# A change to a kernel

A Trainium2 kernel in raw Bass. Each change is traced through the code before it is run; then its result is given, and at the end why.

## The inputs

From the reference program:

~~~python
D_MODEL = 2048
BATCH = 1
SEQ = 256
DEPTH = 2
GRID_W = 64
CTX_LEN = 256
D_MIX = D_MODEL
D_CONV = D_MIX // 4
D_ATTN = D_MIX // 2
D_POOL = D_MIX // 4
N_HEADS = 8
V_DIM = D_ATTN // N_HEADS
QK_DIM = V_DIM // 2
ATTN_SCALE = QK_DIM ** -0.5
Q_BLOCK = 128
CONV_W = 3
POOL_WINDOWS = (2, 4, 8, 16)
N_POOL_GROUPS = 4
POOL_GROUP = D_POOL // N_POOL_GROUPS
ROPE_THETA = 10000.0
LN_EPS = 1e-5
RMS_EPS = 1e-5
DEEPNORM_ALPHA = (2 * DEPTH) ** 0.25
DEEPNORM_BETA = (8 * DEPTH) ** -0.25
SPLIT_SIZES = (D_CONV, D_CONV, D_CONV, D_CONV, D_ATTN, D_ATTN, D_ATTN, D_ATTN, D_POOL, D_POOL)
SPLIT_POINTS = tuple(int(s) for s in np.cumsum(SPLIT_SIZES)[:-1])
D_IN = sum(SPLIT_SIZES)
ATT_K_OFF = 4 * D_CONV + D_ATTN
ATT_V_END = 4 * D_CONV + 3 * D_ATTN
DEPTH_2 = 1
HEAD_DIM = 128
N_HEADS_MOBA = D_MODEL // (2 * HEAD_DIM)
N_HEADS_FOX = D_MODEL // (2 * HEAD_DIM)
MOBA_WIDTH = N_HEADS_MOBA * HEAD_DIM
FOX_WIDTH = N_HEADS_FOX * HEAD_DIM
MOBA_BLOCK = 256
MOBA_TOPK = 3
def setup_inputs(seed=0):
    out = dict(first_inputs(seed))
    for name, value in second_inputs(seed + 1).items():
        if name != "x":
            out[name + "_2"] = value
    return out
def setup_inputs(seed=0):
    import zlib
    import numpy as np
    out = dict(_drawn_inputs(seed))
    spreads = {}
    factors = {'ctx': 2.933,
     'b_mod': 5.718,
     'lam_q1': 8.0,
     'lam_k1': 8.0,
     'lam_q2': 8.0,
     'lam_k2': 8.0,
     'subln_g': 8.0,
     'pool_scale': 8.0,
     'norm_mix_g_2': 5.645,
     'norm_mlp_g_2': 3.241,
     'norm_final_g_2': 2.764}
    for name, (base, spread) in spreads.items():
        noise = np.random.default_rng([zlib.crc32(name.encode()), seed]).standard_normal(out[name].shape)
        drawn = base * np.exp(spread * noise) if base else spread * noise
        out[name] = __import__('jax').numpy.asarray(drawn.astype(out[name].dtype))
    for name, factor in factors.items():
        out[name] = (out[name] * factor).astype(out[name].dtype)
    return out
~~~

## The kernel

This version passes the check below. Parts that the changes do not touch are left out, as marked.

~~~python
import math
from contextlib import ExitStack
import numpy as np
import concourse.bass as bass
from concourse import mybir
F32 = mybir.dt.float32
F32R = mybir.dt.float32r
ALU = mybir.AluOpType
ACT = mybir.ActivationFunctionType
AX = mybir.AxisListType.X
P = 128
D = 2048
TOK = 256
WIDE = 2 * TOK
# ... lines 15 to 17 left out
QK = 64
# ... lines 19 to 22 left out
DIFF_SCALE = QK ** -0.5
# ... lines 24 to 29 left out
SQUARE = 32
# ... lines 31 to 81 left out
class InOrder:
    def __init__(self, engine, own):
        self.engine, self.own, self.base, self.count, self.last = engine, own, 0, 0, None
    def inc_own(self, instruction):
        instruction.then_inc(self.own, 1)
        self.count += 1
        self.last = (self.own, self.base + self.count)
    def inc(self, instruction, semaphore, value):
        instruction.then_inc(semaphore, 1)
        self.last = (semaphore, value)
    def wait_own(self):
        self.engine.wait_ge(*self.last)
    def enter_loop(self, i, steps):
        self.outer = (self.base, self.count, steps)
        self.base, self.count = self.base + self.count + i * steps, 0
        self.last = (self.own, self.base)
    def leave_loop(self, turns):
        base, count, steps = self.outer
        assert self.count == steps, f"the body takes {self.count} steps, not {steps}"
        self.base, self.count = base, count + turns * steps
        self.last = (self.own, self.base + self.count)
class Unit:
    def __init__(self, first, i=0, per=0, j=0):
# ... lines 105 to 109 left out
        place = weight_place(start)
# ... lines 111 to 113 left out
        self.bank = 0 if start < PAIRS else start % 2
# ... lines 115 to 121 left out
        return self
    def early(self, n):
        return self.fixed is not None and self.fixed < n
def two_blocks(nc, stream, tokens, cond, vectors, lam_in, pool_w, w_forget, rope, squares, tables, final_gain, out):
    ctx = ExitStack()
    with ctx:
        at = [16512]
        def place(name, shape, dtype=F32, offset=None):
            here = at[0] if offset is None else offset
            if offset is None:
                at[0] += -(-4 * int(np.prod(shape)) // 32) * 32
                assert at[0] <= nc.sbuf_usable_end, (name, at[0] - nc.sbuf_usable_end)
            return nc.alloc_sbuf_tensor_at(name, [P, *shape], dtype, offset=here)
        def sem(name):
            return ctx.enter_context(nc.semaphore(name))
        raw = place("raw", [RAW_SLOTS, UNIT])
        w_hi = place("w_hi", [SPLIT_SLOTS, HALF], F32R)
        w_lo = place("w_lo", [SPLIT_SLOTS, HALF], F32R)
        x_at = at[0]
        x = place("x", [KT, 2, WIDE], F32R)
        xs = place("xs", [KT, 2, TOK], F32R, x_at)
        gates = place("gates", [2 * KT, TOK], F32, x_at + 4 * KT * WIDE)
        out2_x = place("out2_x", [2, KT, TOK], F32R, x_at + 4 * KT * WIDE)
        mlp_x = place("mlp_x", [KT, 2, TOK], F32R, x_at)
        hidden = place("hidden", [KT, 2, TOK], F32R, x_at + 4 * KT * WIDE)
        res = place("res", [KT, WIDE])
        z = place("z", [2, WIDE])
# ... lines 149 to 161 stand in the diff
        se = place("se", [WIDE])
        shared_at = at[0]
        conv_in = place("conv_in", [2, TOK + 2])
        pad_a = place("pad_a", [2, TOK + 16])
        pad_b = place("pad_b", [2, TOK + 16])
        rope_sb = place("rope_sb", [2, TOK])
        shared_end = at[0]
        ident = place("ident", [P])
        mean_w = place("mean_w", [P])
        pool_sb = place("pool_sb", [P])
        vec = place("vec", [VEC_WIDTH])
        mod = place("mod", [LAYERS * NMOD, 2])
        cond_sb = place("cond_sb", [KT, 2])
        cond_e = place("cond_e", [KT, 2])
        cond_x = place("cond_x", [KT, SQUARE + 2 * (SHARE - 1)])
        chooser = place("chooser", [2 * SHARE])
        gate_ones = place("gate_ones", [SQUARE + 2 * (SHARE - 1)])
        tiny = place("tiny", [64])
        table_sb = place("table_sb", [5, TOK], F32, shared_at)
        wf_raw = place("wf_raw", [KT, HEADS], F32, shared_at + 5120)
        wf_hi = place("wf_hi", [KT, HEADS], F32R, shared_at + 5632)
        wf_lo = place("wf_lo", [KT, HEADS], F32R, shared_at + 6144)
        log_f = place("log_f", [2], F32, shared_at + 6656)
        cum_f = place("cum_f", [2], F32, shared_at + 6688)
        log_b = place("log_b", [2, P], F32, shared_at + 6848)
        assert shared_at + 6848 + 1024 <= shared_end
        def vcol(name, i):
# ... lines 189 to 248 left out
                return res[:, HEADS + h:HEADS + h + n, P * t:P * (t + 1)]
            return res[:, bass.ds(4 + 2 * h + t // 2, n, step=2), TOK + P * (t % 2):TOK + P * (t % 2 + 1)]
        def v2_rows(c, p, t):
            return res[:, HEADS * c + p, TOK + P * t:TOK + P * (t + 1)]
        banks = [ctx.enter_context(nc.psum_tensor(f"bank{n}", [P, WIDE], F32)) for n in range(8)]
        gemm_bank, att = banks[0:2], banks[2:8]
        v_banks = [[att[2:6], [*att[0:2], gemm_bank[1], att[2]]], [[*att[3:6], gemm_bank[1]], att[0:4]]]
        gate_acc = [work[:, 0, :], work[:, 1, :], a_t[:, 0, :], se[:, :]]
        mean_at = [att[1][:, :], att[2][:, 0:TOK]]
        stats_at = [att[2], att[4]]
        last_stats = rstd_at = att[0]
        v2_banks = [att[4:6], gemm_bank, [att[0], att[2]], att[4:6]]
        raw_full = [sem(f"raw_full{n}") for n in range(RAW_SLOTS)]
        hi_done = sem("hi_done")
        lo_done = sem("lo_done")
        mod_mm = sem("mod_mm")
        gate_used = sem("gate_used")
        gate_sum = sem("gate_sum")
        modz_full = sem("modz_full")
        mod_sum = sem("mod_sum")
        mod_done = sem("mod_done")
        half_used = sem("half_used")
        z_full = sem("z_full")
        z_used = sem("z_used")
        z_sum = sem("z_sum")
        se_full = sem("se_full")
        h_full = sem("h_full")
        h_odd = sem("h_odd")
# ... lines 277 to 283 stand in the diff
        exp_done = sem("exp_done")
        a_full = sem("a_full")
        t_done = sem("t_done")
        at_full = sem("at_full")
        v_out = sem("v_out")
        ot_used = sem("ot_used")
        o_done = sem("o_done")
        ss_full = sem("ss_full")
        rs_full = sem("rs_full")
        o_full = sem("o_full")
        ot_done = sem("ot_done")
        pool_d = sem("pool_d")
        pool_mm = sem("pool_mm")
        pool_w_in = sem("pool_w_in")
        xres_in = [sem(f"xres_in{n}") for n in range(2)]
        pivot_done = sem("pivot_done")
        sum_full = sem("sum_full")
        mu_done = sem("mu_done")
        var_full = sem("var_full")
        cen_done = sem("cen_done")
        csq_full = sem("csq_full")
        csq_used = sem("csq_used")
        sq_full = sem("sq_full")
        sq_used = sem("sq_used")
        lnx_done = sem("lnx_done")
        scaled = sem("scaled")
        mean_full = sem("mean_full")
        most_done = sem("most_done")
# ... lines 312 to 355 left out
        def qk_count(l, h, kind):
            return 2 * (HEADS * l + h) + int(kind == "k") + 1
# ... lines 358 to 360 left out
        def in_slots(l):
            found = []
            for p in range(HEADS // 2):
                for s, (kind, half) in enumerate(IN_SLOTS):
# ... lines 365 to 399 left out
        def _(pool):
            own = InOrder(pool, pool_own)
            own.inc_own(pool.memset(pad_a[:], 0.0))
            def windows(l, g):
# ... lines 404 to 411 left out
                for edge in (slice(0, 8), slice(TOK + 8, TOK + 16)):
# ... lines 413 to 435 left out
                own.inc(pool.tensor_tensor(row, dst[:, 0:n, 8:8 + TOK], row, ALU.subtract), pool_d, done + 1)
# ... lines 437 to 482 left out
        def _(act):
# ... lines 484 to 487 left out
            def round_half(unit, g):
# ... lines 489 to 492 left out
                own.inc(act.activation(w_hi[:, 2 * unit.parity + g, :],
                                          raw[:, unit.slot, g * HALF:(g + 1) * HALF], ACT.Copy),
                           hi_done, 2 * unit.number + g + 1)
            def take(unit, gain=None):
# ... lines 497 to 501 left out
                source = gemm_bank[unit.bank]
                if gain is None:
                    last = act.activation(z[:, unit.bank, :], source[:, :], ACT.Copy)
                else:
                    for s in range(2):
                        cols = slice(TOK * s, TOK * (s + 1))
                        last = act.activation(z[:, unit.bank, cols], source[:, cols], ACT.Copy,
# ... lines 509 to 513 left out
            def take_v(l, group, rows, used):
                act.wait_ge(half_used, used)
                for t in rows:
                    bank = v_banks[l][group][t]
                    if group == 0:
                        last = act.activation(v_heads(l, 0, 4, t), bank[:, :].rearrange("p (h d) -> p h d", h=4), ACT.Copy)
                    else:
                        for n in range(2):
                            last = act.activation(v_heads(l, 4 + 2 * n, 2, t),
                                                  bank[:, TOK * n:TOK * (n + 1)].rearrange("p (h d) -> p h d", h=2), ACT.Copy)
# ... lines 524 to 541 left out
            def slot(unit, gate=None, wide=True, after=None, last=False, gain=None, between=None, late=False, chain=None,
                     target=None):
# ... lines 544 to 550 left out
                if gate is not None:
                    if wide:
# ... lines 553 to 555 left out
                    t = WIDE if wide else TOK
                    own.inc(act.activation(se[:, 0:t] if target is None else target, z[:, unit.bank, 0:t], ACT.Tanh, scale=0.5),
# ... lines 558 to 562 left out
            def take_mod(turn, b, row):
                act.wait_ge(mod_mm, mods_before(turn + 1))
                t = 2 * P if turn < KT else WIDE
                own.inc(act.activation(z[:, row, 0:t], gemm_bank[b][:, 0:t], ACT.Copy), modz_full, turn + 1)
            def round_even(k):
# ... lines 568 to 570 left out
                for s in range(2):
                    cols = slice(TOK * s, TOK * (s + 1))
                    last = act.activation(h_tmp[0][:, cols], res[:, k, cols], ACT.Identity,
# ... lines 574 to 576 left out
                act.activation(x[:, k, 0, :], h_tmp[0], ACT.Copy).then_inc(xhi_done, 1)
            act.wait_ge(cond_in, 16)
            act.activation(cond_e[:], cond_sb[:], ACT.Exp, scale=-1.0).then_inc(cond_exp, 1)
            for k in range(KT):
# ... lines 581 to 588 left out
                else:
                    act.wait_ge(h_odd, k // 2 + 1)
                    act.activation(x[:, k, 0, :], h_tmp[1], ACT.Copy).then_inc(xhi_done, 1)
# ... lines 592 to 596 left out
            def softmax(count, t_list):
                for n, t in enumerate(t_list):
                    act.wait_ge(top_done, count + n + 1)
# ... lines 600 to 602 left out
                    own.inc(last, exp_done, count + n + 1)
            def scores(t, m):
                return att[2 * t + m][:, :] if t < 2 else att[4 + m][:, TOK * (t - 2):TOK * (t - 1)]
            def late_tile(k):
                act.activation(x_late[:, k, 0, :], res[:, LATE[k], TOK:WIDE], ACT.Copy).then_inc(xhi_done, 1)
# ... lines 608 to 616 left out
                late_tile(15)
            def layer_in(l):
                n_tiles = 4 if l == 0 else 2
                for unit, s, kind, p, half, wide in in_slots(l):
                    h = 2 * p + half
                    gate = {"ag": half, "cg": 2, "pg": 3}.get(kind)
                    if gate is not None:
                        gate = 16 * l + 4 * p + gate
                    early = l == 1 and kind in ("cg", "pg")
                    def chain():
                        if kind in ("cu", "cg"):
                            n = 3 if l == 0 else 2
                            head = 2 * p + int(kind == "cg")
                            for c in range(n):
                                act.wait_ge(t_done, t_banks(l, head) + c + 1)
                                own.inc(act.activation(a_t[:, c, :], att[c][:, :], ACT.Copy),
                                           at_full, t_banks(l, head) + c + 1)
                        elif s in (5, 10):
                            head = 2 * p + int(s == 10)
                            act.wait_ge(o_done, 8 * l + head + 1)
                            for t in range(n_tiles):
                                if t:
                                    own.wait_own()
                                squares = act.activation(junk, att[3][:, P * t:P * (t + 1)], ACT.Square,
                                                         accum_out=o_ss[:, t:t + 1])
                                if t < n_tiles - 1:
                                    own.inc_own(squares)
                            own.inc(squares, ss_full, 8 * l + head + 1)
# ... lines 645 to 653 stand in the diff
                            take_mod(KT + (unit.fixed - PAIRED) // 16, 1, 1)
                        if kind == "ag":
                            softmax(tiles(l, h), range(n_tiles))
                        elif not early:
                            chain()
                        if l == 0 and p == 3 and s in (8, 10):
                            y_tile(wide_tile(int(s == 10)), int(s == 10), slice(0, WIDE))
                        if l == 1 and p == 3 and 7 <= s <= 10:
                            if s == 7:
                                act.wait_ge(ot_used, 8 + 6)
                                act.wait_ge(z_used, unit.taken - 7)
                            for k in range(3 * s - 21, 3 * s - 18):
                                late_tile(k)
                    if l == 0 and (unit.fixed - PAIRED) % 16 == 15 and s != 3:
                        take_mod(KT + (unit.fixed - PAIRED) // 16, 1, 1)
                    def rest_of_operand():
                        if l == 1:
                            round_half(unit.ahead(2), 0)
                            last_tiles(unit)
                            return
                        act.wait_ge(lo_done, 2 * W_OUT0 + 1)
                        for k in range(WIDE_FIRST, KT):
                            if k == 13:
                                act.wait_ge(y_all, 1)
                            y_tile(wide_tile(k), k, slice(0, WIDE))
                        round_half(unit.ahead(2), 1)
                    slot(unit, gate=gate, wide=wide, after=after, chain=chain if early else None,
# ... lines 681 to 711 left out
            def norm(l, t):
                square(l, KT - 1, 1)
                if l == 0:
                    act.wait_ge(gate_sum, 1)
                    act.wait_ge(z_used, taken_before(W_IN1))
                    own.inc(act.activation(z[:, 1, :], gemm_bank[0][:, :], ACT.Copy), modz_full, TURNS + 1)
                for k in range(KT):
                    act.wait_ge(scaled, 16 * l + k + 1)
                    if l == 0:
# ... lines 721 to 723 left out
                        for s in range(2):
                            cols = slice(TOK * s, TOK * (s + 1))
                            last = act.activation(h[:, cols], res[:, k, cols], ACT.Identity,
# ... lines 727 to 729 left out
                        act.activation(x[:, k, 0, :], h, ACT.Copy).then_inc(xhi_done, 1)
# ... lines 731 to 734 left out
                    else:
# ... lines 736 to 738 left out
                        act.activation(xs[:, k, 0, :], r, ACT.Copy, scale=vcol("norm_mix_g", k)).then_inc(xhi_done, 1)
# ... lines 740 to 746 left out
            def y_tile(target, k, cols):
                act.activation(target[:, 0, 0:cols.stop - cols.start], res[:, k, cols], ACT.Copy).then_inc(xhi_done, 1)
# ... lines 749 to 757 left out
            act.activation(wf_hi[:], wf_raw[:], ACT.Copy).then_inc(f_hi, 1)
# ... lines 759 to 765 left out
            def take_v2(group):
                act.wait_ge(half_used, 2 * (W_IN2 + (7 if group < 2 else 4 * group + 3)) + 2)
                for t in range(2):
                    own.inc(act.activation(res[:, 4 * group:4 * group + 4, TOK + P * t:TOK + P * (t + 1)],
                                              v2_banks[group][t][:, :].rearrange("p (h d) -> p h d", h=4), ACT.Copy,
# ... lines 771 to 781 left out
            def softmax2(p, kind):
                count = TILES1 + 2 * p + kind
                act.wait_ge(top_done, count + 1)
                for t in range(2):
                    keys = P * (t + 1)
                    last = act.activation(work[:, 2 * kind + t, 0:keys], work[:, 2 * kind + t, 0:keys], ACT.Exp,
                                          bias=top_s[:, 2 * kind + t:2 * kind + t + 1], scale=HEAD_SCALE,
                                          accum_out=sums[:, 2 * kind + t:2 * kind + t + 1])
                own.inc(last, exp_done, count + 1)
            for p in range(HEADS):
                for s, kind in enumerate(IN2_SLOTS):
                    unit = Unit(W_IN2 + V_UNITS2 + SLOTS2 * p + s)
                    def after():
                        if kind in ("ga0", "gb0"):
                            c = int(kind == "gb0")
                            act.wait_ge(t_done, TBANKS1 + 2 * p + c + 1)
                            own.inc(act.activation(a_t[:, c, 0:3 * P], att[2][:, 0:3 * P], ACT.Copy),
# ... lines 799 to 802 left out
                        if p == HEADS - 1 and k is not None:
                            y_tile(proj_tile(k), k, slice(TOK, WIDE))
                    def rest_of_operand():
                        act.wait_ge(lo_done, 2 * W_PROJ)
                        for k in range(PROJ_FIRST, KT):
                            if k == KT - 1:
                                act.wait_ge(y_all, 2)
                            y_tile(proj_tile(k), k, slice(TOK, WIDE))
                        round_half(unit.ahead(2), 1)
                    gate = 32 + 4 * p + s - 4 if s >= 4 else None
                    target = gates[:, KT * int(kind[1] == "b") + 2 * p + s % 2, :] if s >= 4 else None
                    slot(unit, gate=gate, wide=False, after=after, target=target,
                         between=rest_of_operand if p == HEADS - 1 and kind == "gb1" else None)
            with act.Fori(0, 4) as i:
                own.enter_loop(i, 0)
                for j in range(4):
# ... lines 819 to 822 left out
                    act.activation(z_b[:, j % 2, :], att[j % 2][:, :], ACT.Copy, scale=0.5)
                    own.inc(act.activation(z[:, j % 2, :], gemm_bank[j % 2][:, :], ACT.Copy, scale=0.5),
# ... lines 825 to 827 left out
                    act.activation(out2_x[:, 0, 4 * i + j, :], res[:, 4 * i + j, TOK:WIDE], ACT.Copy).then_inc(xhi_done, 1)
                own.leave_loop(4)
            with act.Fori(0, 4) as i:
                own.enter_loop(i, 0)
                for j in range(4):
                    unit = Unit(W_OUT2, i, 4, j)
                    k = 4 * i + j
                    def after():
                        act.wait_ge(h_full, k + 1)
                        act.activation(mlp_x[:, k, 0, :], h_tmp[j % 2][:, 0:TOK], ACT.Copy).then_inc(xhi_done, 1)
# ... lines 838 to 841 left out
            def up(first, c):
                with act.Fori(0, 4) as i:
                    own.enter_loop(i, 0)
                    for j in range(4):
                        unit = Unit(first, i, 4, j).taken_as(taken_before(W_MLP) + 16 * c + 4 * i + j)
                        k = 4 * i + j
                        def after():
                            act.wait_ge(h_full, 16 + 16 * c + k + 1)
                            act.activation(hidden[:, k, 0, :], h_tmp[0][:, 0:TOK], ACT.Copy).then_inc(xhi_done, 1)
                            if c == 0 and j % 2:
                                m = 2 * i + j // 2
                                act.wait_ge(turned, m + 1)
                                act.activation(res[:, bass.ds(m, 2, step=8), TOK:WIDE], halves(att[4 + j // 2][:, :]), ACT.Copy)\
# ... lines 855 to 867 left out
            def scale_out(t, pieces, full):
                act.wait_ge(token_done, t + 1)
                for n in pieces:
                    act.activation(by_token(t, n), by_token(t, n), ACT.Copy, scale=token_rstd[:, t:t + 1])\
# ... lines 872 to 896 left out
        def _(dve):
# ... lines 898 to 914 left out
            def rest_half(unit, g):
                dve.wait_ge(hi_done, 2 * unit.number + g + 1)
                n = 2 * unit.parity + g
                own.inc(dve.tensor_tensor(w_lo[:, n, :], raw[:, unit.slot, g * HALF:(g + 1) * HALF],
                                             w_hi[:, n, :].bitcast(F32), ALU.subtract),
                           lo_done, 2 * unit.number + g + 1)
            def slot(unit, epilogue, before=None, after=None, last=False, between=None, late=False, tail=None, apart=False):
# ... lines 922 to 929 left out
                own.inc(epilogue(z[:, unit.bank, :]), z_used, unit.taken + 1)
# ... lines 931 to 975 left out
            def modulation(turn, b, places):
                dve.wait_ge(mod_sum, turn + 1)
                sums_at = gemm_bank[b][:, 0:8 * SHARE].rearrange("p (c g s) -> p g c s", c=4, s=2)
                for m, first, n, c, width in places:
                    for s in range(2):
                        target = mod[:, m:m + width * n, s].rearrange("p (g c) -> p g c", g=n)
                        bias = vec[:, VEC_COLS["b_mod"] + m:VEC_COLS["b_mod"] + m + width * n]
                        last = dve.tensor_tensor(target, sums_at[:, first:first + n, c:c + width, s],
                                                 bias.rearrange("p (g c) -> p g c", g=n), ALU.add)
                own.inc(last, mod_done, turn + 1)
            def rest_tile(n, k, source, target, t):
                dve.wait_ge(xhi_done, 16 * n + k + 1)
                own.inc(dve.tensor_tensor(target[:, 1, 0:t], source, target[:, 0, 0:t].bitcast(F32),
                                             ALU.subtract), x_full, 16 * n + k + 1)
            def rest_x(n, k, source, target, t):
                rest_tile(n, k, source, target[:, k], t)
# ... lines 992 to 1001 left out
            for k in range(KT):
# ... lines 1003 to 1005 left out
                if k % 2:
# ... lines 1007 to 1010 left out
                    for s in range(2):
                        cols = slice(TOK * s, TOK * (s + 1))
                        last = dve.tensor_scalar(h_tmp[1][:, cols], res[:, k, cols], mod[:, KT + k, s:s + 1],
# ... lines 1014 to 1031 left out
            for l in range(LAYERS):
                tt(tiny[:, 4 * l + 2:4 * l + 3], tiny[:, 4 * l + 1:4 * l + 2], tiny[:, 4 * l:4 * l + 1], ALU.subtract)
# ... lines 1034 to 1040 left out
            def layer_in(l):
                n_tiles = 4 if l == 0 else 2
                ycols = slice(0, WIDE) if l == 0 else slice(TOK, WIDE)
                t_y = ycols.stop - ycols.start
                nseq = t_y // TOK
                def seq(ap):
                    return ap.rearrange("p (n t) -> p n t", t=TOK)
                for unit, s, kind, p, half, wide in in_slots(l):
                    h = 2 * p + half
                    gate = {"ag": half, "cg": 2, "pg": 3}.get(kind)
                    if gate is not None:
                        gate = 16 * l + 4 * p + gate
                    def twice_silu(zz):
                        dve.wait_ge(se_full, gate + 1)
                        stt(se[:, 0:t_y], se[:, 0:t_y], 1.0, zz, ALU.add, ALU.mult)
                    def scale_output():
                        hh = 8 * l + 2 * p + int(s == 10)
                        dve.wait_ge(rs_full, hh + 1)
                        for t in range(n_tiles):
                            last = dve.tensor_scalar(o_sb[:, P * t:P * (t + 1)], att[3][:, P * t:P * (t + 1)],
                                                     o_rs[:, t:t + 1], None, ALU.mult)
                        own.inc(last, o_full, hh + 1)
                    def epilogue(zz):
                        if not wide:
                            ins = dve.tensor_tensor(zz[:, 0:TOK], zz[:, 0:TOK], zz[:, TOK:WIDE], ALU.add)
                            if gate is None:
                                own.inc_own(ins)
                            else:
                                own.inc(ins, z_sum, gate - 16 + 1)
# ... lines 1070 to 1089 stand in the diff
                        if kind == "cu":
                            return dve.tensor_copy(res[:, 4 * p + 2, ycols], zt)
                        y = res[:, 4 * p + 2, ycols]
                        if kind == "cc":
                            tt(conv_in[:, 0:nseq, 1:TOK + 1], seq(zt), seq(y), ALU.mult)
                            own.wait_own()
                            w = [vcol("conv_w", 12 * l + 4 * c + p) for c in range(3)]
                            ts(seq(y), conv_in[:, 0:nseq, 0:TOK], w[0], ALU.mult)
                            own.wait_own()
                            stt(seq(y), conv_in[:, 0:nseq, 1:TOK + 1], w[1], seq(y), ALU.mult, ALU.add)
                            own.wait_own()
                            return stt_i(seq(y), conv_in[:, 0:nseq, 2:TOK + 2], w[2], seq(y), ALU.mult, ALU.add)
                        if kind == "cb":
                            return dve.tensor_tensor(y, y, zt, ALU.mult)
                        if kind == "cg":
                            twice_silu(zt)
                            own.wait_own()
                            return stt_i(y, se[:, 0:t_y], 0.5, y, ALU.mult, ALU.mult)
                        y = res[:, 4 * p + 3, ycols]
                        if kind == "pu":
                            return dve.tensor_copy(y, zt)
                        if l == 1:
                            scale_output()
                        twice_silu(zt)
                        dve.wait_ge(pool_mm, 4 * l + p + 1)
                        own.wait_own()
                        return stt_i(y, att[5][:, 0:t_y], vcol("pool_scale", 4 * l + p), se[:, 0:t_y],
                                     ALU.mult, ALU.mult)
                    def before():
                        if s in (3, 8):
                            h = 2 * p + int(s == 8)
                            for t in range(n_tiles):
# ... lines 1122 to 1129 left out
                    def after():
                        if kind == "ag":
                            for group in ((0,), (1,), (2, 3))[:n_tiles - 1 if l == 0 else 2]:
                                dve.wait_ge(s_done, tiles(l, h) + group[-1] + 1)
# ... lines 1134 to 1174 left out
            def residual(l, k, b, loaded):
                def epilogue(zz):
                    if l == 0:
                        dve.wait_ge(xres_in[b], 16 * loaded)
                        return stt_i(res[:, k, :], x_res[b], ALPHA, zz, ALU.mult, ALU.add)
                    tt(zz[:, 0:TOK], zz[:, 0:TOK], zz[:, TOK:WIDE], ALU.add)
                    own.wait_own()
                    r = res[:, k, 0:TOK]
                    return stt_i(r, zz[:, 0:TOK], mod[:, NMOD + 2 * KT + k, 0:1], r, ALU.mult, ALU.add)
# ... lines 1184 to 1227 left out
            def add(k):
                def epilogue(zz):
                    tt(zz[:, 0:TOK], zz[:, 0:TOK], zz[:, TOK:WIDE], ALU.add)
                    own.wait_own()
                    r = res[:, k, 0:TOK]
                    return dve.tensor_tensor(r, r, zz[:, 0:TOK], ALU.add)
                return epilogue
            def finish_rsqrt(t, eps, n, variance=att[1], target=rstd):
# ... lines 1236 to 1242 left out
                tt(target[:, 0:t], rstd[:, 0:t], newton[:, 0:t], ALU.mult)
                own.wait_own()
            def norm(l, t):
# ... lines 1246 to 1256 left out
                own.inc(stt_i(norm_var[:, 0:n], square_cols, LN_EPS, norm_var[:, 0:n], ALU.add, ALU.subtract), var_full, l + 1)
                own.inc(dve.memset(tiny[:, 62:63], 0.0), csq_used, 16 * l + KT)
                def minus(k):
                    tt(res[:, k, 0:t], res[:, k, 0:t], mean, ALU.subtract)
                def rest(k):
# ... lines 1262 to 1265 left out
                    own.inc(stt_i(xs[:, k, 1, :], res[:, k, 0:TOK], vcol("norm_mix_g", k),
                                  xs[:, k, 0, :].bitcast(F32), ALU.mult, ALU.subtract), x_full, 16 * 4 + k + 1)
# ... lines 1268 to 1325 left out
            own.inc(dve.tensor_tensor(wf_lo[:], wf_raw[:], wf_hi[:].bitcast(F32), ALU.subtract), f_lo, 1)
            norm(1, TOK)
            finish_rsqrt(TOK, RMS_EPS, 2, target=rms_mix)
# ... lines 1329 to 1346 left out
            own.inc(dve.tensor_tensor(log_rows, log_rows, gate_rows, ALU.subtract), f_full, 1)
# ... lines 1348 to 1357 left out
            for p in range(HEADS):
                for s, kind in enumerate(IN2_SLOTS):
# ... lines 1360 to 1362 left out
                    def epilogue(zz):
                        zt = zz[:, 0:TOK]
                        cols = slice(TOK * c, TOK * (c + 1))
                        tt(zt, zt, zz[:, TOK:WIDE], ALU.add)
                        own.wait_own()
                        if kind[0] in "qk":
                            target = q_t if kind[0] == "q" else k_t
                            return dve.tensor_tensor(target[:, cols], zt, rms_mix, ALU.mult)
# ... lines 1371 to 1396 left out
                    def after():
                        if kind in ("qb", "ga0"):
                            c = int(kind == "ga0")
                            count = TILES1 + 2 * p + c
                            dve.wait_ge(s_done, count + 1)
                            dve.wait_ge(o_done, HEADS1 + 2 * p)
                            for t in range(2):
                                keys = P * (t + 1)
                                w = work[:, 2 * c + t, 0:keys]
                                sc = att[c][:, TOK * t:TOK * t + keys]
                                if c == 0:
                                    stt(w, table_sb[:, t, 0:keys], vcol("slope", p), sc, ALU.mult, ALU.add)
                                else:
                                    stt(w, sc, cum_f[:, t:t + 1], table_sb[:, 2 + t, 0:keys], ALU.add, ALU.add)
# ... lines 1411 to 1415 left out
                            own.inc(dve.tensor_scalar(top_s[:, 2 * c:2 * c + 2], top[:, 2 * c:2 * c + 2],
                                                         -HEAD_SCALE, None, ALU.mult), top_done, count + 1)
# ... lines 1418 to 1432 left out
            with dve.Fori(0, 4) as i:
                own.enter_loop(i, STEPS["proj"])
                for j in range(4):
                    unit = Unit(W_PROJ, i, 4, j)
                    k = 4 * i + j
                    def epilogue(zz):
                        zb = z_b[:, j % 2, :]
                        tt(zz[:, 0:TOK], zz[:, 0:TOK], zz[:, TOK:WIDE], ALU.add)
                        tt(zb[:, 0:TOK], zb[:, 0:TOK], zb[:, TOK:WIDE], ALU.add)
                        own.wait_own()
                        stt(zz[:, 0:TOK], gates[:, k, :], 1.0, zz[:, 0:TOK], ALU.add, ALU.mult)
                        stt(zb[:, 0:TOK], gates[:, KT + k, :], 1.0, zb[:, 0:TOK], ALU.add, ALU.mult)
                        own.wait_own()
                        return dve.tensor_tensor(res[:, k, TOK:WIDE], zz[:, 0:TOK], zb[:, 0:TOK], ALU.add)
# ... lines 1447 to 1486 left out
            for c in range(4):
                def up(unit, k):
                    def epilogue(zz):
                        tt(zz[:, 0:TOK], zz[:, 0:TOK], zz[:, TOK:WIDE], ALU.add)
                        own.wait_own()
                        stt(h_tmp[0][:, 0:TOK], zz[:, 0:TOK], 0.0, zz[:, 0:TOK], ALU.max, ALU.mult)
# ... lines 1493 to 1564 left out
        def _(pe):
            def product(unit, mode, phase, operand, halfway=None):
                bank = gemm_bank[unit.bank]
                tile = operand if callable(operand) else lambda k: operand[:, k]
                for g in range(2):
# ... lines 1570 to 1584 left out
                    if mode == "wide":
                        for kk in range(KT // 2):
# ... lines 1587 to 1591 left out
                            pe.matmul(bank[:, :], hi, tile(k)[:, 0, :], start=k == 0, stop=False)
                            pe.matmul(bank[:, :], hi, tile(k)[:, 1, :], start=False, stop=False)
                            ins = pe.matmul(bank[:, :], lo, tile(k)[:, 0, :], start=False, stop=k == KT - 1)
                    else:
                        apart = mode == "pair"
                        b = att[unit.bank] if apart and g == 1 else bank
# ... lines 1598 to 1607 left out
            def value_half(unit, g, begin, to, phase, operand, ready=None, also=None, rows_of=None):
                pe.wait_ge(lo_done, 2 * unit.number + g + 1)
                n = 2 * unit.parity + g
                for kk in range(2):
# ... lines 1612 to 1614 left out
                    if k == 0 and phase and ready is None:
                        pe.wait_ge(xhi_done, 16 * phase + 1)
                        for t, bank in enumerate(to):
                            rows = slice(P * t, P * (t + 1))
                            pe.matmul(bank[:, :], operand[:, k, 0, rows], hi, start=True, stop=False)
                            pe.matmul(bank[:, :], operand[:, k, 0, rows], lo, start=False, stop=False)
                        pe.wait_ge(x_full, 16 * phase + 1)
                        for t, bank in enumerate(to):
                            pe.matmul(bank[:, :], operand[:, k, 1, P * t:P * (t + 1)], hi, start=False, stop=False)
# ... lines 1624 to 1629 left out
                    for t, bank in enumerate(to):
# ... lines 1631 to 1634 left out
                        rows = slice(P * t, P * (t + 1))
                        pe.matmul(bank[:, :], operand[:, k, 0, rows], hi, start=k == 0, stop=False)
                        pe.matmul(bank[:, :], operand[:, k, 0, rows], lo, start=False, stop=False)
                        ins = pe.matmul(bank[:, :], operand[:, k, 1, rows], hi, start=False, stop=k == KT - 1)
                ins.then_inc(half_used, 1)
            def mod_product(u, b):
                place, q = mod_place(u), u % 4
                turn, group, first, end = mod_rows(u)
                window = slice(2 * (SHARE - 1 - group), 2 * (SHARE - 1 - group) + SQUARE)
                pe.wait_ge(raw_full[place % RAW_SLOTS], 16 * (place // RAW_SLOTS + 1))
                for j in range(4):
                    rows = slice(SQUARE * j, SQUARE * (j + 1))
                    ins = pe.matmul(gemm_bank[b][rows, :], cond_x[:, 4 * q + j, window],
                                    raw[:, place % RAW_SLOTS, WIDE * j:WIDE * (j + 1)], start=u == first, stop=u == end)
                ins.then_inc(mod_mm, 1)
            def mod_early(u):
                place, side = mod_place(u), u % 2
                pe.wait_ge(raw_full[place % RAW_SLOTS], 16 * (place // RAW_SLOTS + 1))
                for n in range(KT):
                    rows = slice(SQUARE * (n % 4), SQUARE * (n % 4 + 1))
                    ins = pe.matmul(gemm_bank[0][rows, P * side:P * (side + 1)],
# ... lines 1656 to 1676 left out
            def stay_awake(bank, count):
                for n in range(count):
                    pe.matmul(bank[0:SQUARE, 0:TOK], cond_x[:, 0, 0:SQUARE], cond_rows[:, 0:TOK], start=True, stop=True)
            cond_rows = cond_x.rearrange("p k f -> p (k f)")
            def value_tile(k, group, rows_of):
# ... lines 1682 to 1686 left out
                for t in rows_of:
                    bank, rows = v_banks[0][group][t], slice(P * t, P * (t + 1))
                    pe.matmul(bank[:, :], x[:, k, 0, rows], hi, start=k == 0, stop=False)
                    pe.matmul(bank[:, :], x[:, k, 0, rows], lo, start=False, stop=False)
                    ins = pe.matmul(bank[:, :], x[:, k, 1, rows], hi, start=False, stop=k == KT - 1)
# ... lines 1692 to 1719 left out
                        for g in range(2):
                            value_half(Unit(8 + kq), g, 4 * kq + 2 * g, v_banks[0][1], 0, x, rows_of=range(3, 4))
                    return
                for kq in range(4):
                    for g in range(2):
                        value_half(Unit(first + kq), g, 4 * kq + 2 * g, v_banks[1][0], 2, x)
                def ready(t):
                    if t >= 2:
                        pe.wait_ge(v_out, 8 * l + t - 1)
                for kq in range(4):
                    unit = Unit(first + 4 + kq)
                    for g in range(2):
                        value_half(unit, g, 4 * kq + 2 * g, v_banks[l][1], 2 * l, x, ready)
            def turn_output(l, h):
                pe.wait_ge(o_full, 8 * l + h + 1)
                for t in range(4 if l == 0 else 2):
                    ins = pe.transpose(att[4][:, P * t:P * (t + 1)], o_sb[:, P * t:P * (t + 1)], ident[:])
                ins.then_inc(ot_done, 1)
            def layer_in(l):
                n_tiles = 4 if l == 0 else 2
                ycols = slice(0, WIDE) if l == 0 else slice(TOK, WIDE)
                values(l)
                for unit, s, kind, p, half, wide in in_slots(l):
                    halfway = mod_beside(unit.fixed) if l == 0 else None
                    product(unit, "wide" if wide else "narrow", 2 * l, x, halfway)
                    if kind == "ag":
                        h = 2 * p + half
# ... lines 1747 to 1760 stand in the diff
                        for t in range(2):
                            pe.wait_ge(a_full, tiles(l, h) + t + 1)
                            for c in range(4):
                                ins = pe.transpose(att[t][:, P * c:P * (c + 1)], probs(t, 0)[:, P * c:P * (c + 1)],
                                                   ident[:])
                            ins.then_inc(t_done, 1)
                        if l == 0:
                            pe.wait_ge(a_full, tiles(l, h) + 4)
                            for t in range(2, 4):
                                for c in range(2):
                                    n = 2 * (t - 2) + c
                                    ins = pe.transpose(att[2][:, P * n:P * (n + 1)], probs(t, 0)[:, P * c:P * (c + 1)],
                                                       ident[:])
                            ins.then_inc(t_done, 1)
                        if s == 9:
                            pe.wait_ge(pool_w_in, 64 * l + 16 * p + 16)
                            pe.wait_ge(pool_d, 4 * l + p + 1)
                            pe.wait_ge(exp_done, tiles(l, h) + n_tiles)
                            pe.matmul(att[5][:, 0:ycols.stop - ycols.start], pool_sb[:, :],
                                      res[:, 4 * p + 3, ycols], start=True, stop=True).then_inc(pool_mm, 1)
                    elif s in (5, 10):
                        h = 2 * p + int(s == 10)
                        pe.wait_ge(at_full, t_banks(l, h) + (3 if l == 0 else 2))
                        for t in range(n_tiles):
                            o = att[3][:, P * t:P * (t + 1)]
                            n_keys = 4 if t < 2 else 2
                            for c in range(n_keys):
# ... lines 1788 to 1803 left out
            def means(l, t):
                pe.wait_ge(sum_full, l + 1)
                n = t // P
                def columns(bank, w, source):
                    for b in range(n):
                        ins = pe.matmul(bank[:, w * n + b:w * n + b + 1], source[:, P * b:P * (b + 1)], mean_w[:, 0:1],
# ... lines 1810 to 1821 left out
                if l == 0:
                    pe.wait_ge(gate_used, KT)
                    pe.wait_ge(z_full, Unit(W_OUT0 + 14).taken + 1)
                    for g in range(SHARE):
                        window = slice(2 * (SHARE - 1 - g), 2 * (SHARE - 1 - g) + SQUARE)
# ... lines 1827 to 1841 left out
            for k in range(KT):
                unit = Unit(W_OUT0 + k)
                product(unit, "wide", 1, wide_tile)
# ... lines 1845 to 1876 left out
            for p in range(HEADS):
                for s, kind in enumerate(IN2_SLOTS):
# ... lines 1879 to 1895 left out
                    if kind in ("ga0", "gb0"):
                        c = int(kind == "gb0")
                        pe.wait_ge(a_full, TILES1 + 2 * p + c + 1)
                        for n, (t, kb) in enumerate(((0, 0), (1, 0), (1, 1))):
# ... lines 1900 to 1902 left out
                    if kind in ("qb", "ga0"):
# ... lines 1904 to 1907 left out
                        for t in range(2):
                            keys = P * (t + 1)
                            o = att[c][:, TOK * t:TOK * t + keys]
                            q = q_t[:, TOK * c + P * t:TOK * c + P * (t + 1)]
                            ins = pe.matmul(o, q, k_t[:, TOK * c:TOK * c + keys], start=True, stop=c == 0)
                            if c == 1:
                                ins = pe.matmul(o, log_b[:, 0, :], table_sb[:, 4, 0:keys], start=False, stop=t == 0)
# ... lines 1915 to 1917 left out
                        ins.then_inc(s_done, 1)
# ... lines 1919 to 1941 left out
            def by_tokens(c, unit, q, b, tokens=range(2)):
                for g in range(2):
                    pe.wait_ge(lo_done, 2 * unit.number + g + 1)
                    n = 2 * (unit.parity) + g
                    for kk in range(2):
# ... lines 1947 to 1950 left out
                        for t in tokens:
                            bank = att[2 + 2 * b + t]
                            h_hi = hidden[:, k, 0, P * t:P * (t + 1)]
                            pe.matmul(bank[:, :], h_hi, hi, start=k == 0, stop=False)
                            pe.matmul(bank[:, :], h_hi, lo, start=False, stop=False)
                            ins = pe.matmul(bank[:, :], hidden[:, k, 1, P * t:P * (t + 1)], hi, start=False, stop=k == KT - 1)
# ... lines 1957 to 2041 left out
def shape_tables():
    n = QK // 4
# ... lines 2044 to 2061 left out
    for g, w in enumerate(WINDOWS):
# ... lines 2063 to 2099 left out
~~~

## The check

Each version is built for the chip and then run in the instruction-level simulator with its race detector on. The run must end, and the outputs must be finite and agree with the reference within bounds. A version can fail by a data race, a semaphore race, a deadlock, NaN or inf, wrong values, a read of memory that it has not written, or a refusal by the build. The simulator fills memory that was never written with NaN and refuses most reads of bytes that still belong to an earlier tile.

## Change 1, to the kernel above

~~~diff
--- before.py
+++ after.py
@@ -149,13 +149,14 @@
         q_at = at[0]
         q_t = place("q_t", [WIDE])
         k_t = place("k_t", [WIDE])
-        qk_hi = place("qk_hi", [2, WIDE], F32R, q_at)
+        q_x = place("q_x", [2, TOK], F32R, q_at)
+        context_q, context_k = (place(f"context_{n}", [TOK], F32, q_at + 8 * TOK + 4 * TOK * i) for i, n in enumerate("qk"))
         v_last = place("v_last", [2, WIDE])
         gain_sb = place("gain_sb", [D], F32, q_at)
         wide_first = place("wide_first", [2, 2, WIDE], F32R, q_at)
         work_at = at[0]
         work = place("work", [6, WIDE])
-        qk_lo = place("qk_lo", [2, WIDE], F32R, work_at + 16 * WIDE)
+        k_x = place("k_x", [2, WIDE], F32R, work_at + 16 * WIDE)
         proj_first = [place(f"proj_first{n}", [2, 2, TOK], F32R, here)
                       for n, here in enumerate((q_at + 4 * D // 2, work_at + 16 * WIDE, q_at))]
         a_t = place("a_t", [3, WIDE])
@@ -277,7 +278,7 @@
         xhi_done = sem("xhi_done")
         x_full = sem("x_full")
         y_all = sem("y_all")
-        turned_pairs = sem("turned_pairs")
+        qk_ready = sem("qk_ready")
         qk_rounded = sem("qk_rounded")
         s_done = sem("s_done")
         top_done = sem("top_done")
@@ -645,9 +646,11 @@
                     def after():
                         if kind in ("q", "k"):
                             count = qk_count(l, h, kind)
-                            t = WIDE if wide else TOK
-                            act.wait_ge(turned_pairs, count)
-                            own.inc(act.activation(qk_hi[:, int(kind == "k"), 0:t], z[:, unit.bank, 0:t], ACT.Copy),
+                            rounded = q_x[:, 0, :] if kind == "q" else k_x[:, 0, :]
+                            act.wait_ge(qk_ready, count)
+                            if l == 0:
+                                act.activation((context_q if kind == "q" else context_k)[:], z[:, unit.bank, TOK:WIDE], ACT.Copy)
+                            own.inc(act.activation(rounded, z[:, unit.bank, 0:TOK if kind == "q" else WIDE], ACT.Copy),
                                        qk_rounded, count)
                         if l == 0 and kind == "ag" and (unit.fixed - PAIRED) % 16 == 14:
                             act.wait_ge(z_used, unit.taken + 1)
@@ -1070,20 +1073,18 @@
                             own.wait_own()
                         zt = zz[:, 0:t_y]
                         if kind in ("q", "k"):
-                            count, part = qk_count(l, h, kind), int(kind == "k")
-                            t = WIDE if wide else TOK
+                            count = qk_count(l, h, kind)
+                            target, cols = (q_x, slice(0, TOK)) if kind == "q" else (k_x, slice(0, WIDE))
                             own.inc_own(dve.stream_shuffle(se[:, 0:TOK], zz[:, 0:TOK],
                                                         [(n + 16) % 32 for n in range(32)]))
                             own.wait_own()
                             tt(zz[:, 0:TOK], zz[:, 0:TOK], rope_sb[:, 0, :], ALU.mult)
                             tt(se[:, 0:TOK], se[:, 0:TOK], rope_sb[:, 1, :], ALU.mult)
                             own.wait_own()
-                            own.inc(dve.tensor_tensor(zz[:, 0:TOK], zz[:, 0:TOK], se[:, 0:TOK], ALU.add),
-                                       turned_pairs, count)
+                            own.inc(dve.tensor_tensor(zz[:, 0:TOK], zz[:, 0:TOK], se[:, 0:TOK], ALU.add), qk_ready, count)
                             own.wait_own()
                             dve.wait_ge(qk_rounded, count)
-                            return dve.tensor_tensor(qk_lo[:, part, 0:t], zz[:, 0:t], qk_hi[:, part, 0:t].bitcast(F32),
-                                                     ALU.subtract)
+                            return dve.tensor_tensor(target[:, 1, :], zz[:, cols], target[:, 0, :].bitcast(F32), ALU.subtract)
                         if kind == "ag":
                             dve.wait_ge(se_full, gate + 1)
                             return stt_i(res[:, 4 * p + half, ycols], se[:, 0:t_y], 1.0, zt, ALU.add, ALU.mult)
@@ -1747,14 +1748,19 @@
                         pe.wait_ge(z_used, unit.taken)
                         pe.wait_ge(v_out, 8 * l + 8)
                         pe.wait_ge(ot_used, 8 * l + h)
-                        for t in range(n_tiles):
-                            keys = slice(0, WIDE) if t < 2 else slice(TOK, WIDE)
-                            for n, (a, b) in enumerate(((qk_hi, qk_hi), (qk_hi, qk_lo), (qk_lo, qk_hi))):
-                                for m in range(2):
-                                    rows = slice(QK * m, QK * (m + 1))
-                                    o = att[2 * t + m][:, :] if t < 2 else att[4 + m][:, TOK * (t - 2):TOK * (t - 1)]
-                                    ins = pe.matmul(o, a[rows, 0, P * t:P * (t + 1)], b[rows, 1, keys],
+                        maps = [slice(0, QK), slice(QK, P)]
+                        for t in range(2):
+                            mine = slice(P * t, P * (t + 1))
+                            for n, (a, b) in enumerate(((0, 0), (0, 1), (1, 0))):
+                                for m, rows in enumerate(maps):
+                                    ins = pe.matmul(att[2 * t + m][:, :], q_x[rows, a, mine], k_x[rows, b, :],
                                                     start=n == 0, stop=n == 2)
+                            ins.then_inc(s_done, 1)
+                        for t in range(2, n_tiles):
+                            mine = slice(P * (t - 2), P * (t - 1))
+                            for m, rows in enumerate(maps):
+                                ins = pe.matmul(att[4 + m][:, TOK * (t - 2):TOK * (t - 1)], context_q[rows, mine],
+                                                context_k[rows, :], start=True, stop=True)
                             ins.then_inc(s_done, 1)
                     elif s in (4, 9):
                         h = 2 * p + int(s == 9)
~~~

### Trace

1. The hunks in order.
 - Placement: `qk_hi` [2,512] at `q_at` gives way to `q_x` [2,256] F32R plus `context_q` and `context_k` [256] F32. `qk_lo` [2,512] at `work_at + 16 * WIDE` gives way to `k_x` [2,512] F32R.
 - Semaphores: `turned_pairs` becomes `qk_ready`.
 - ScalarE `after`: the rounded copy goes to `q_x[:,0]` or `k_x[:,0]`, and for l == 0 a copy of `z[:, unit.bank, TOK:WIDE]` goes to a context buffer.
 - VectorE epilogue: the remainder goes to `target[:, 1, :]`.
 - TensorE scores: tiles 0 and 1 use `q_x` and `k_x` in three products; tiles 2 and 3 use one F32 product in att[4] and att[5].

2. Bytes at `q_at`. `q_t` and `k_t` are 2048 B each, so the pair reserves 0..4095. `q_x` takes 2*256*4 = 2048 B, 0..2047. `context_q` starts at 8*256 = 2048 and ends at 3071; `context_k` starts at 3072 and ends at 4095. `v_last` starts at 4096, so nothing spills. All three pass an explicit offset, so `at[0]` does not grow.

3. Bytes in `work`. 16*512 = 8192 is the start of row 4 of six 2048 B rows. `k_x` takes 4096 B, rows 4 and 5, the range `qk_lo` had. `k_x[:,0]` is row 4 and `k_x[:,1]` row 5.

4. Are the ScalarE operands written before they are read? `take` writes `z` from PSUM, and VectorE handles the unit after that. Its last rotary add carries `own.inc(..., qk_ready, count)`, and ScalarE does `act.wait_ge(qk_ready, count)` before both copies. The context columns TOK:WIDE are not touched by the rotation, and their producer was the same take. In layer 0 four tiles existed and the old code rounded `WIDE if wide`, with tile 2 and 3 queries at columns 256..511, so q is wide there. The layer 0 context copy reads real values.

5. In layer 1, q needs columns 0:256 only, since n_tiles is 2. k is copied at full WIDE. The old layer 1 tiles read `keys = slice(0, WIDE)` of the k part, so a meaningful k had to be wide; the flag itself comes from `in_slots`, whose body is partly left out. `q_x` is never read past 256 columns: `mine` is 0:128, then 128:256.

6. Does the single increment on `qk_rounded` cover the context copy? Two ScalarE instructions run: the context copy without an increment, then the rounded copy with one. The Trainium skill's ScalarE and TensorE pages call the ScalarE queue strict FIFO. The two write disjoint bytes, so only completion of the first before the second's signal matters; `take` has the same form in its two-column loop, two writes with one signal on the last. VectorE waits for `qk_rounded`, then releases `z_used`.

7. Can TensorE read too soon? Before the scores it does `pe.wait_ge(z_used, unit.taken)`, which covers every unit taken before the "ag" unit, so q and k included. Each of those increments follows the VectorE wait on `qk_rounded`. Hence `q_x[:,0]`, `k_x[:,0]` and both context buffers, and the VectorE remainders, are ordered before the first score.

8. Count check. `qk_count` for l=0,h=0: q 1, k 2. For h=1: q 3, k 4. For l=1,h=7: 2*15+1 = 31 and 32. Each head adds one `qk_ready` and one `qk_rounded` per kind in that order, and the context copy adds none. Counts agree.

9. Write after read for the next head. Could ScalarE overwrite `context_q` while TensorE still reads it for tile 3 of the previous head? The next q copy waits for `qk_ready`, which needs that unit's `z`, which needs `half_used` from a product queued behind the scores. The Trainium skill says matmuls start and complete in program order. The next q is after the previous "ag", as the old single `qk_hi` also required. This closes.

10. `k_x[:,0]` is now a ScalarE write to row 4, at the k slot. Rows 4 and 5 appear to serve layer 0 tiles 2 and 3 probabilities. TensorE transposes those at s = 4 or 9, waiting for `a_full` of all four tiles. The next k comes through a product queued after those transposes, then `half_used`, the take, `z_full` and `qk_ready`. VectorE's own earlier accesses to the row precede its `qk_ready`. Ordered.

11. Does VectorE or ScalarE overwrite `k_x` with new probabilities while scores still read it? VectorE's last layer 0 group is (2, 3) and waits for `s_done` at `tiles + 4`, after all four score tiles. Groups 0 and 1 land in rows 0 to 3 by the two-maps-per-tile pattern; the exact line is left out. With `k_x` read only by tiles 0 and 1, this is no tighter than before.

12. At l = 0, p = 3, s = 8, `y_tile(wide_tile(0), ...)` rewrites `q_at`. It runs after `softmax(tiles(l, h), range(n_tiles))`, which waits `top_done` for tile 3, which follows `s_done` for tile 3. The final reads of `q_x` and context buffers are done. The remainder half over the context bytes waits further, on `xhi_done`.

13. Scores in PSUM. t=0: att[0], att[1]; t=1: att[2], att[3]; start on n=0, stop on n=2, per bank. While VectorE reads banks 0 and 1 after the first `s_done`, TensorE writes others. t=2 writes columns 0:256 of att[4] and att[5], t=3 columns 256:512. The t=3 start clears the bank's written bits, but the t=2 result is a finished one-matmul group and data stays. Map 0 uses rows 0..63 and only even banks here, map 1 rows 64..127 and only odd banks, so two row tiles never share a bank.

14. Increments of `s_done`: l=0 gives 2+2 = 4, l=1 gives 2+0 = 2, equal to n_tiles as before. The signal hangs on the m=1 matmul, later in issue order than m=0.

15. Operand legality. Tiles 0 and 1 pair F32R with F32R, every byte written through an F32R tensor. Tiles 2 and 3 pair F32 with F32, both written as F32. Contraction is 64 on both sides with matching start partitions 0 or 64; stationary width 128, moving 256 or 512. Nothing in the Trainium skill forbids fp32 at a 64-row tile.

16. Arithmetic. hi*hi + hi*lo + lo*hi is unchanged for tiles 0 and 1. Tiles 2 and 3 use unrounded fp32 once, at least as accurate. Context queries 0:128 and 128:256 against keys 256..511 of the old numbering match.

17. New layer 1 footprints: bytes 1024..2047 at `q_at`, and the upper half of row 4, which layer 1 did not use before. `x_late`, `junk` and `o_sb` have placement lines that are left out, so overlap cannot be settled. Layer 0 already used those bytes at head rate. `context_q` is also filled one slot earlier than the k part it replaces, and only a left-out alias could care.

18. Weighing: no printed line yields a fault. The riskiest new access is ScalarE's write of the context buffers, which carries no increment of its own. It is closed by the FIFO queue with `qk_rounded`, then `pe.wait_ge(z_used, unit.taken)`. The residual risk is an unseen alias of the layer 1 bytes. The forecast is that the version passes.

Verdict before the run: it passes the check (chance of passing: 84 in 100).

### Result

The version passed the check. It also gave the right result on a Trainium2 chip.

## Why change 1 passed

A near version failed with a data race:

~~~text
RaceCondition: Single-core race (core 0)
READ(z_59) without proper synchronization with prior op WRITE(z_59) which is Activation instruction #96, but this READ is only synchronized with Activation instructions through #90.
Prior Instruction I-1017 : ACT Activation wait:S[half_used]>=26 out=[dt.float32@z_59_set:[[1024, 128], [1, 512]]] in=[dt.float32@bank0_set:[[512, 128], [1, 512]], 0, 1, 0] func=ActivationFunctionType.Copy  update:S[z_full]++1
Current Instruction I-1020 : ACT Activation out=[dt.float32@context_q_63_set:[[256, 128], [1, 256]]] in=[dt.float32@z_59_set+256:[[1024, 128], [1, 256]], 0, 1, 0] func=ActivationFunctionType.Copy 
~~~

From that version to this one:

~~~diff
--- before.py
+++ after.py
@@ -648,7 +648,7 @@
                             count = qk_count(l, h, kind)
                             rounded = q_x[:, 0, :] if kind == "q" else k_x[:, 0, :]
+                            act.wait_ge(qk_ready, count)
                             if l == 0:
                                 act.activation((context_q if kind == "q" else context_k)[:], z[:, unit.bank, TOK:WIDE], ACT.Copy)
-                            act.wait_ge(qk_ready, count)
                             own.inc(act.activation(rounded, z[:, unit.bank, 0:TOK if kind == "q" else WIDE], ACT.Copy),
                                        qk_rounded, count)
~~~

The weak place is the new ScalarE copy into `context_q`. It reads `z[:, unit.bank, TOK:WIDE]`, which the same engine wrote shortly before in `take`.

The rotation changes only `zz[:, 0:TOK]`, so the context half looks free to copy at once. Queue order does not make that read safe: the near version put the copy ahead of the wait. The message pairs I-1017, the `z` write that raises `z_full`, with I-1020, the copy to `context_q`, synchronized only with Activation instructions through #90, not #96.

Here `act.wait_ge(qk_ready, count)` stands before both copies. VectorE raises `qk_ready` on the rotary add, after working on that `z`. ScalarE therefore learns through VectorE that its own write has finished. The likely link is VectorE's wait on `z_full`, in left-out lines of its `slot`. The earlier kernel's `act.wait_ge(turned_pairs, count)` gave its single wide copy the same protection.

The deciding rule, that ScalarE's read of its own write needs proper synchronization and that queue order alone is none, comes from the message. The Trainium skill's VectorE page agrees: it measured such stale reads on VectorE, and on ScalarE for an accumulator output used as `scale`. The near version on a chip: not run.

The trace in hindsight. The forecast was right. Step 4 decided it: it put `act.wait_ge(qk_ready, count)` "before both copies" and led the chain back to the take. Step 18 left this read out of its summary. It ranked the copy's missing increment first and named the FIFO queue as part of the closure, though queue order alone does not protect the read in the near version's message.

For the citation in step 6, the skill's TensorE and PSUM pages call the queue strict FIFO. The fact itself stands. Steps 5, 9, 10, 11, 12 and 17 leaned on left-out lines: the slot order, the probability rows, `wide_tile` and the aliases of the layer 1 bytes. The pass settles these for the simulator, and the right result on the chip agrees for that run.

To carry over. When a copy is added that reads a buffer the same engine has just written, check that a wait whose semaphore path covers that write, or an explicit drain, stands before the copy, even if the other engine changes only different columns.
